# A change to a kernel

A Trainium2 kernel in raw Bass. Each change is traced through the code before it is run; then its result is given, and at the end why.

## The inputs

From the reference program:

~~~python
D_MODEL = 1024
BATCH = 1
SEQ = 1024
DEPTH = 1
DEC_BATCH = 1
DEC_SEQ = 64
PAST_LEN = 512
CHUNK = 64
D_MIX = D_MODEL
D_POOL = D_MIX // 2
D_CONV = D_MIX - D_POOL
POOL_WINDOWS = (2, 4, 8, 16)
N_POOL_GROUPS = len(POOL_WINDOWS)
POOL_GROUP_DIM = D_POOL // N_POOL_GROUPS
POOL_STATE = max(POOL_WINDOWS) - 1
CONV_WIDTH = 31
CONV_STATE = CONV_WIDTH - 1
D_IN = D_POOL + 2 * D_CONV
N_EXPERT_GROUPS = 4
EXPERTS_PER_GROUP = 8
N_EXPERTS = N_EXPERT_GROUPS * EXPERTS_PER_GROUP
TOP_K = 2
D_FF_EXPERT = D_MODEL // 2
MOE_BLOCK = 128
EPS = 1e-6
kernel_name = "hybrid_pool_conformer_hmoe_stream_step"
_drawn_inputs = setup_inputs
def setup_inputs(seed: int = 0) -> dict:
    key = jax.random.key(seed)
    ks = jax.random.split(key, 24)
    f32 = jnp.float32
    nrm = lambda k, shp, s: jax.random.normal(k, shp, f32) * s
    L = DEPTH
    return {
        "x_prompt": nrm(ks[0], (BATCH, SEQ, D_MODEL), 1.0),
        "x_sample": nrm(ks[1], (DEC_BATCH, DEC_SEQ, D_MODEL), 1.0),
        "state_pool": nrm(ks[2], (L, DEC_BATCH, POOL_STATE, D_POOL), 1.0),
        "state_conv": nrm(ks[3], (L, DEC_BATCH, CONV_STATE, D_CONV), 0.5),
        "norm1_g": 1.0 + nrm(ks[4], (L, D_MODEL), 0.02),
        "w_in": nrm(ks[5], (L, D_MODEL, D_IN), D_MODEL ** -0.5),
        "pool_lin": nrm(ks[6], (L, N_POOL_GROUPS, POOL_GROUP_DIM, POOL_GROUP_DIM), POOL_GROUP_DIM ** -0.5),
        "pool_scale": 1.0 + nrm(ks[7], (L, D_POOL), 0.02),
        "conv_dw": nrm(ks[8], (L, CONV_WIDTH, D_CONV), CONV_WIDTH ** -0.5),
        "conv_dw_b": nrm(ks[9], (L, D_CONV), 0.02),
        "conv_ln_g": 1.0 + nrm(ks[10], (L, D_CONV), 0.02),
        "conv_ln_b": nrm(ks[11], (L, D_CONV), 0.02),
        "w_out": nrm(ks[12], (L, D_MIX, D_MODEL), D_MIX ** -0.5),
        "b_out": nrm(ks[13], (L, D_MODEL), 0.02),
        "norm2_g": 1.0 + nrm(ks[14], (L, D_MODEL), 0.02),
        "w_rg": nrm(ks[15], (L, D_MODEL, N_EXPERT_GROUPS), D_MODEL ** -0.5),
        "b_rg": nrm(ks[16], (L, N_EXPERT_GROUPS), 0.01),
        "w_re": nrm(ks[17], (L, N_EXPERT_GROUPS, D_MODEL, EXPERTS_PER_GROUP), D_MODEL ** -0.5),
        "b_re": nrm(ks[18], (L, N_EXPERT_GROUPS, EXPERTS_PER_GROUP), 0.01),
        "w_eg": nrm(ks[19], (L, N_EXPERTS, D_MODEL, D_FF_EXPERT), D_MODEL ** -0.5),
        "w_eu": nrm(ks[20], (L, N_EXPERTS, D_MODEL, D_FF_EXPERT), D_MODEL ** -0.5),
        "w_ed": nrm(ks[21], (L, N_EXPERTS, D_FF_EXPERT, D_MODEL), D_FF_EXPERT ** -0.5),
        "norm_f_g": 1.0 + nrm(ks[22], (D_MODEL,), 0.02),
    }
def setup_inputs(seed=0):
    import zlib
    import numpy as np
    out = dict(_drawn_inputs(seed))
    spreads = {}
    factors = {'conv_ln_g': 13.426,
     'conv_ln_b': 15.115,
     'b_rg': 58.931,
     'b_re': 18.763,
     'norm_f_g': 22.449,
     'pool_scale': 13.129,
     'norm1_g': 2.686,
     'conv_dw_b': 2.741,
     'b_out': 5.922,
     'norm2_g': 6.252}
    for name, (base, spread) in spreads.items():
        noise = np.random.default_rng([zlib.crc32(name.encode()), seed]).standard_normal(out[name].shape)
        drawn = base * np.exp(spread * noise) if base else spread * noise
        out[name] = __import__('jax').numpy.asarray(drawn.astype(out[name].dtype))
    for name, factor in factors.items():
        out[name] = (out[name] * factor).astype(out[name].dtype)
    return out
~~~

## The kernel

This version passes the check below. Parts that the changes do not touch are left out, as marked.

~~~python
from contextlib import ExitStack
import concourse.bass as bass
from concourse import mybir
F32 = mybir.dt.float32
F32R = mybir.dt.float32r
I32 = mybir.dt.int32
U32 = mybir.dt.uint32
ALU = mybir.AluOpType
ACT = mybir.ActivationFunctionType
AX_X = mybir.AxisListType.X
P = 128
BANK = 512
# ... lines 13 to 15 left out
def trunk_kernel(nc, x_prompt, x_sample, state_pool, state_conv, norm1_g, w_in, pool_lin, pool_scale,
                 conv_dw, conv_dw_b, conv_ln_g, conv_ln_b, w_out, b_out, norm2_g, w_rg, b_rg, w_re,
# ... lines 18 to 20 left out
    SEQ, D = x_prompt.shape[1], x_prompt.shape[2]
    DEC = x_sample.shape[1]
    KD = D // P
    PS, DPOOL = state_pool.shape[2], state_pool.shape[3]
    CS, DCONV = state_conv.shape[2], state_conv.shape[3]
    TAPS = CS + 1
    NG = pool_lin.shape[1]
    NC = DCONV // P
    GROUPS, PER = w_re.shape[1], w_re.shape[3]
    E = GROUPS * PER
    FF = w_eg.shape[3]
    KF = FF // P
    T = SEQ + DEC
    NT = -(-T // P)
    ROWS = [min(P, T - t * P) for t in range(NT)]
    BLOCKS = [(0, BANK), (BANK, BANK), (SEQ, DEC)]
# ... lines 37 to 43 stand in the diff
    PAIRS = E // 2
    MAX_PAIRS = NBLK // 2
    ctx = ExitStack()
    with ctx:
        def sb(name, shape, dt=F32):
            return ctx.enter_context(nc.sbuf_tensor(name, shape, dt))
        def sem(name):
            return ctx.enter_context(nc.semaphore(name))
        hm_dram = nc.dram_tensor("hm_scratch", [T, D], F32).ap()
        x2_dram = nc.dram_tensor("x2_scratch", [T, D], F32).ap()
        y2_dram = nc.dram_tensor("y2_scratch", [2 * T, D], F32).ap()
        big = sb("big", [P, 2 * KD * T], F32R)
        ring = sb("ring", [P, 4 * D], F32R)
        hTr = sb("hTr", [P, 2 * FF], F32R)
        xT_h = big[:, 0:KD * T].rearrange("p (k t) -> p k t", k=KD)
        xT_l = big[:, KD * T:2 * KD * T].rearrange("p (k t) -> p k t", k=KD)
        wo_h = big[:, 0:KD * D].rearrange("p (k n) -> p k n", k=KD)
        wo_l = big[:, KD * D:2 * KD * D].rearrange("p (k n) -> p k n", k=KD)
# ... lines 62 to 64 left out
        part_h = [ring[:, s * 2 * D:s * 2 * D + D].rearrange("p (k n) -> p k n", k=KD) for s in range(2)]
        part_l = [ring[:, s * 2 * D + D:(s + 1) * 2 * D].rearrange("p (k n) -> p k n", k=KD) for s in range(2)]
        hT_h = hTr[:, 0:FF].rearrange("p (k n) -> p k n", k=KF)
        hT_l = hTr[:, FF:2 * FF].rearrange("p (k n) -> p k n", k=KF)
        SZ_V, SZ_U, SZ_H = NC * VW, NG * UW, NC * HW_
# ... lines 70 to 74 left out
            return arena[:, at[0] - size:at[0]]
        r_v, r_u, r_h = region(SZ_V), region(SZ_U), region(SZ_H)
        r_s1, r_s2, r_x, r_w, r_t = region(SZ_S1), region(SZ_S2), region(SZ_X), region(SZ_W), region(SZ_T)
        v_ext = r_v.rearrange("p (c t) -> p c t", c=NC)
# ... lines 79 to 89 stand in the diff
        Mx = r_s2[:, D:D + 2 * NT * E].rearrange("p (s e) -> p s e", e=E)
        MS = sb("MS", [P, NT, E])
        prod_t = r_s2[:, D + 2 * NT * E:D + 2 * NT * E + 2 * E].rearrange("p (k e) -> p k e", e=E)
        prod = r_s2[:, 0:2 * NT * E].rearrange("p (s e) -> p s e", e=E)
        assert 2 * T < 4096 and NT == KD + 1 and 2 * KD * (T - D) >= KD * P and SEQ == KD * P
        hots = ([big[:, 2 * KD * D + i * P:2 * KD * D + (i + 1) * P] for i in range(KD)] +
                [hTr[:, i * P:(i + 1) * P] for i in range(KD)] +
                [ring[:, 3 * D + i * P:3 * D + (i + 1) * P] for i in range(2 * NT - 2 * KD)])
        hot_b = ring[:, 2 * D:2 * D + 2 * NT * NBLK].rearrange("p (s b) -> p s b", b=NBLK)
# ... lines 99 to 104 stand in the diff
        xe = xt
        ye = [r_s1[:, 0:D], r_s1[:, D:2 * D]]
        act_t = [r_t[:, 0:FF], r_t[:, FF:2 * FF]]
        hid = [r_s2[:, 0:FF], r_s2[:, FF:2 * FF]]
# ... lines 109 to 116 left out
        mean_w = sb("mean_w", [P, P])
        iota_i = r_s1[:, BANK:BANK + P].bitcast(I32)
        iota = sb("iota", [P, P])
        grp = sb("grp", [P, E])
        tok_i = r_s1[:, BANK + P:BANK + P + 2 * NT].bitcast(I32)
        tokv = sb("tokv", [P, 2 * NT])
        inv_cnt = sb("inv_cnt", [P, PS])
        eps = sb("eps", [P, 1])
        NROW = TAPS + 4 + PS + CS
        rows = r_s1[0:NROW, 0:BANK]
        cols = sb("cols", [P, NC, NROW])
        R_B, R_LG, R_LB, R_SC = TAPS, TAPS + 1, TAPS + 2, TAPS + 3
        R_SP, R_SV = TAPS + 4, TAPS + 4 + PS
        plin = sb("plin", [P, NG, P])
# ... lines 131 to 158 left out
        idx_f = sb("idx_f", [P, 2, NBLK])
        s_idx = sb("s_idx", [P, 1 + NBLK], U32)
        g_idx = sb("g_idx", [P, NBLK + 2], U32)
        cur = sb("cur", [P, 4], U32)
        warm = sb("warm", [P, 1])
        ps = ctx.enter_context(nc.psum_tensor("ps", [P, 8 * BANK], F32))
        def banks(a, n):
            return ps[:, a * BANK:(a + n) * BANK]
        z_ps = [banks(0, 3), banks(3, 3)]
        x_ps = banks(6, 2).rearrange("p (k n) -> p k n", k=KD)
        xa_ps = [x_ps, banks(4, 2).rearrange("p (k n) -> p k n", k=KD)]
        cols_ps = banks(3, 1)[:, 0:NC * NROW].rearrange("p (c r) -> p c r", c=NC)
        st_ps = [banks(6, 1), banks(7, 1)]
        mean_ps = [banks(6, 1), banks(0, 1), banks(1, 1)]
        var_ps = [banks(7, 1), banks(1, 1), banks(0, 1)]
# ... lines 174 to 176 left out
        ix_ps = banks(0, 1)[:, 0:NBLK]
        xe_ps = banks(0, 2).rearrange("p (k n) -> p k n", k=KD)
        gate_ps, up_ps = banks(2, 1), banks(3, 1)
        h_ps = banks(4, 1).rearrange("p (k n) -> p k n", k=KF)
        ye_ps = banks(5, 2)
        const_done = sem("const_done")
# ... lines 183 to 188 stand in the diff
        wh_done, wl_done, z_done, sg_done, v_done, u_done, pad_done = map(sem, (
            "wh_done", "wl_done", "z_done", "sg_done", "v_done", "u_done", "pad_done"))
        conv_step, conv_done, st_tr, st_done, st_out, win_step, d_done, pl_done, yp_done = map(sem, (
            "conv_step", "conv_done", "st_tr", "st_done", "st_out", "win_step", "d_done", "pl_done", "yp_done"))
        mean_done, cen_done, sq_done, var_done, lnsd_done, lnrs_done, nrm_done, mix_done = map(sem, (
            "mean_done", "cen_done", "sq_done", "var_done", "lnsd_done", "lnrs_done", "nrm_done", "mix_done"))
        mh_done, ml_done, out_done, xb_done, x2_done, sum2_done, sd2_done, rs2_done, hm_done = map(sem, (
            "mh_done", "ml_done", "out_done", "xb_done", "x2_done", "sum2_done", "sd2_done", "rs2_done", "hm_done"))
        x2_out = [sem("x2_out0"), sem("x2_out1")]
        hm_out = [sem("hm_out0"), sem("hm_out1")]
        hmtr_done, hmT_done, lg_done, lg_read, rt_step, rt_done, exp_done = map(sem, (
            "hmtr_done", "hmT_done", "lg_done", "lg_read", "rt_step", "rt_done", "exp_done"))
        counted, rk_done, hot_done, ix_done, plan_done, idx_done = map(sem, (
            "counted", "rk_done", "hot_done", "ix_done", "plan_done", "idx_done"))
        raw_in = [sem(f"raw_in{s}") for s in range(6)]
        high_done, low_dve, low_pool, piece_used = map(sem, ("high_done", "low_dve", "low_pool", "piece_used"))
        gath = [sem("gath0"), sem("gath1")]
        scat = [sem("scat0"), sem("scat1")]
        xe_tr, xe_high, xe_low, silu_done, act_done, h_tr, h_high, h_low, ye_done, cur_done, zero_done = map(sem, (
            "xe_tr", "xe_high", "xe_low", "silu_done", "act_done", "h_tr", "h_high", "h_low", "ye_done", "cur_done",
            "zero_done"))
        f_x = [sem(f"f_x{s}") for s in range(FB)]
        f_in = [sem(f"f_in{s}") for s in range(FB)]
        gf_in, f_acc, f_sum, f_sd, f_rs, f_y = map(sem, ("gf_in", "f_acc", "f_sum", "f_sd", "f_rs", "f_y"))
        f_out = [sem(f"f_out{s}") for s in range(FB)]
        prod_done, help_done, win_done, scaled_done, wl_dve = map(sem, (
            "prod_done", "help_done", "win_done", "scaled_done", "wl_dve"))
        sc_all, cur_seen, placed = sem("scattered"), sem("cur_seen"), sem("placed")
        def x_rows(t):
            return x_prompt[0, t * P:(t + 1) * P, :] if t * P < SEQ else x_sample[0, :, :]
        KINDS = [("gate", 0), ("value", 0), ("gate", 1), ("value", 1), ("gate", 2), ("value", 2), ("pool", 3),
                 ("gate", 3), ("value", 3), ("pool", 2), ("pool", 1), ("pool", 0)]
        CHUNKS = [{"pool": 0, "value": DPOOL, "gate": DPOOL + DCONV}[kind] + c * P for kind, c in KINDS]
        NCH = len(CHUNKS)
        POOL_ORDER = [c for kind, c in KINDS if kind == "pool"]
        J = {kc: j for j, kc in enumerate(KINDS)}
# ... lines 225 to 231 stand in the diff
                  (0, "d", 0), (0, "d", 1), (1, "u", 0), (1, "u", 1), (1, "d", 0), (1, "d", 1)]
        NP = len(PIECES)
        POOL_PIECES = (5, 11)
        def low_count(n):
            mine = [m for m in range(NP) if (m in POOL_PIECES) == (n in POOL_PIECES)]
            return (low_pool if n in POOL_PIECES else low_dve), len(mine), mine.index(n) + 1
# ... lines 238 to 252 left out
        def _(sp):
# ... lines 254 to 260 left out
            for src in (conv_dw[0], conv_dw_b, conv_ln_g, conv_ln_b, pool_scale, state_pool[0, 0], state_conv[0, 0]):
                n = src.shape[0]
                sp.dma_start(rows[r0:r0 + n, :], src).then_inc(rows_in, 16)
                r0 += n
            def load_w_in(j):
                if j >= 3:
                    sp.wait_ge(wl_done, j - 2)
                src = w_in[0, :, CHUNKS[j]:CHUNKS[j] + P].rearrange("(k p) n -> p k n", p=P)
                sp.dma_start(w_raw[j % 3].rearrange("p (k n) -> p k n", k=KD), src).then_inc(w_in_s[j % 3], 16)
# ... lines 270 to 275 left out
            for g in range(GROUPS):
                at_g = GROUPS + g * PER
                sp.dma_start(w_rt[:, :, at_g:at_g + PER],
# ... lines 279 to 281 left out
                         b_re[0].rearrange("g e -> (g e)").partition_broadcast(P)).then_inc(consts_in, 16)
            sp.dma_start(g2_bc[:, :], norm2_g[0].partition_broadcast(P)).then_inc(consts_in, 16)
            sp.dma_start(bo_bc[:, :], b_out[0].partition_broadcast(P)).then_inc(consts_in, 16)
# ... lines 285 to 310 stand in the diff
                sp.wait_ge(x2_done, t + 1)
                sp.dma_start(x2_dram[t * P:t * P + ROWS[t], :], xt[t % 2][0:ROWS[t], :]).then_inc(x2_out[t % 2], 16)
                sp.wait_ge(hm_done, t + 1)
# ... lines 314 to 320 left out
            def weights(j, overflow):
# ... lines 322 to 325 left out
                for n, (b, m, half) in enumerate(PIECES):
                    w = {"g": w_eg, "u": w_eu, "d": w_ed}[m]
                    src = w[0, bass.ds(e[b], 1), :, :].rearrange("a (p k) n -> p (a k n)", p=P)
                    wait_low(sp, j, n - 6)
                    sp.dma_start(raw[n % 6], src[:, half * HP:(half + 1) * HP]).then_inc(raw_in[n % 6], 16)
# ... lines 331 to 348 left out
            for t in range(NT):
                sp.wait_ge(f_y, t + 1)
                dst = y_prompt[0, t * P:(t + 1) * P, :] if t * P < SEQ else y_sample[0, :, :]
# ... lines 352 to 356 left out
            sp.wait_ge(st_out, 64)
# ... lines 358 to 360 left out
        def _(act):
            act.sem_inc(high_done, NP)
            act.sem_inc(silu_done, 2)
# ... lines 364 to 377 stand in the diff
                               ACT.Copy).then_inc(xh_done, 1)
            act.wait_ge(const_done, 1)
            for t in range(NT):
# ... lines 381 to 384 left out
                act.activation(junk[0:r, :], xa[t][0:r, :], ACT.Square,
                               accum_out=stat[0:r, 0, t:t + 1]).then_inc(sum1_done, 1)
                act.wait_ge(sum1_done, t + 1)
                act.activation(stat[0:r, 1, t:t + 1], stat[0:r, 0, t:t + 1], ACT.Sqrt, bias=eps[0:r, :],
                               scale=1.0 / D).then_inc(sd1_done, 1)
                if t >= 2:
                    x_high(t - 2)
                if t == 3:
                    act.wait_ge(rows_tr, 1)
                    act.activation(cols[:, :, :], cols_ps, ACT.Copy).then_inc(cols_done, 1)
                if t in (4, 6):
                    w_high(t // 2 - 2)
            x_high(NT - 2)
            x_high(NT - 1)
            def gate(c):
                act.wait_ge(z_done, J["gate", c] + 1)
                if c:
                    act.wait_ge(v_done, c)
                act.activation(sg, z_ps[J["gate", c] % 2][:, 0:T], ACT.Sigmoid).then_inc(sg_done, 1)
            def pool_in(g):
                j = J["pool", g]
                act.wait_ge(z_done, j + 1)
                z = z_ps[j % 2]
                act.activation(u_ext[:, g, PS:PS + SEQ], z[:, 0:SEQ], ACT.Copy)
                act.activation(u_end[:, g, 0, :], z[:, SEQ - PS:SEQ], ACT.Copy)
                act.activation(u_end[:, g, 1, :], z[:, T - PS:T], ACT.Copy)
                act.activation(u_ext[:, g, PS + SEQ + PS:UW], z[:, SEQ:T], ACT.Copy).then_inc(u_done, 1)
            made = [0]
            def products(n):
                a, b = PART["B"]
                for j in range(made[0], made[0] + n):
                    scale = cols[:, HELPED, j:j + 1]
                    if j == 0:
                        act.wait_ge(v_done, HELPED + 1)
                        act.activation(hc[:, HELPED, a:b], v_ext[:, HELPED, a:b], ACT.Identity, scale=scale,
                                       bias=cols[:, HELPED, R_B:R_B + 1]).then_inc(prod_done, 1)
                    else:
                        if j >= 3:
                            act.wait_ge(help_done, j - 1)
                        act.activation(taps_pr[j % 2], v_ext[:, HELPED, a + j:b + j], ACT.Copy,
                                       scale=scale).then_inc(prod_done, 1)
                made[0] += n
            def window_scale(g):
                i = POOL_ORDER.index(g)
                act.wait_ge(win_done, i + 1)
                src = win[g % 2][:, PS:UW]
                act.activation(src, src, ACT.Copy, scale=1.0 / (2 << g)).then_inc(scaled_done, 1)
            def state_rows(s):
# ... lines 433 to 440 stand in the diff
                    pool_in(c)
                if j + 2 < NCH:
                    w_high(j + 2)
# ... lines 444 to 446 left out
                if step_j == 8:
                    window_scale(3)
                if step_j == 11:
                    window_scale(2)
# ... lines 451 to 482 stand in the diff
                for c in range(NC):
# ... lines 484 to 496 stand in the diff
                if t >= 2:
                    act.wait_ge(out_done, t - 1)
                act.activation(part_h[t % 2][:, 0:NG, 0:r], u_ext[:, :, tok:tok + r], ACT.Copy)
                act.activation(part_h[t % 2][:, NG:KD, 0:r], hc[:, :, hc_at(tok):hc_at(tok) + r],
                               ACT.Copy).then_inc(mh_done, 1)
            def hm_turned(t):
# ... lines 503 to 505 left out
                act.activation(hmT[:, :, 0:ROWS[t]], x_ps[:, :, 0:ROWS[t]], ACT.Copy).then_inc(hmT_done, 1)
            act.wait_ge(yp_done, NG)
            mix_high(0)
            mix_high(1)
            for t in range(NT):
# ... lines 511 to 514 left out
                if t in (0, 2):
                    act.wait_ge(var_done, t + 1)
                act.activation(junk[0:r, :], xt[t % 2][0:r, :], ACT.Square,
                               accum_out=stat[0:r, 3, t:t + 1]).then_inc(sum2_done, 1)
                act.wait_ge(sum2_done, t + 1)
                act.activation(stat[0:r, 4, t:t + 1], stat[0:r, 3, t:t + 1], ACT.Sqrt, bias=eps[0:r, :],
                               scale=1.0 / D).then_inc(sd2_done, 1)
# ... lines 522 to 539 left out
            def high(j, n):
                act.wait_ge(raw_in[n % 6], 32 * j + 16 * (n // 6 + 1))
                act.wait_ge(piece_used, NP * j + n + 1 + (NP - 4))
                act.activation(we_h[n % 4], raw[n % 6], ACT.Copy).then_inc(high_done, 1)
            def rows_high(j, b):
                act.wait_ge(xe_tr, 2 * j + 1 + b)
                act.activation(part_h[b], xe_ps, ACT.Copy).then_inc(xe_high, 1)
# ... lines 547 to 550 left out
            def result(j, b):
                act.wait_ge(piece_used, NP * j + (NP + 8, NP)[b])
                act.wait_ge(scat[b], 16 * (j + 1))
                act.activation(ye[b], ye_ps, ACT.Copy).then_inc(ye_done, 1)
# ... lines 555 to 573 left out
            for t in range(NT):
# ... lines 575 to 581 left out
                act.activation(stat[0:r, 1, t:t + 1], stat[0:r, 0, t:t + 1], ACT.Sqrt, bias=eps[0:r, :],
                               scale=1.0 / D).then_inc(f_sd, 1)
        @block.tensor
        def _(pe):
# ... lines 586 to 592 left out
            def turn_x(t):
# ... lines 594 to 597 left out
                for k in range(KD):
                    ins = pe.transpose(xa_ps[t % 2][:, k, 0:r], xa[t][0:r, k * P:(k + 1) * P], ident[0:r, 0:r])
                ins.then_inc(xtr_done, 1)
            def in_proj(j, n):
                tok, w = BLOCKS[n]
                ins = product(z_ps[j % 2][:, tok:tok + w],
                              [(part_h[j % 2][:, k, :], part_l[j % 2][:, k, :], xT_h[:, k, tok:tok + w],
                                xT_l[:, k, tok:tok + w]) for k in range(KD)], True)
                if n == 2:
                    ins.then_inc(z_done, 1)
            def turn_state(s):
                for c in range(NC):
                    if s < 2:
                        end = CS + SEQ if s == 0 else VW
                        ins = pe.transpose(st_ps[s % 2][0:CS, c * P:(c + 1) * P], v_ext[:, c, end - CS:end], ident[:, :])
# ... lines 613 to 618 stand in the diff
                if t == 1:
                    pe.wait_ge(rows_in, 16 * 7)
                    for c in range(NC):
                        ins = pe.transpose(cols_ps[:, c, :], rows[:, c * P:(c + 1) * P], ident[0:NROW, 0:NROW])
                    ins.then_inc(rows_tr, 1)
                if t == per_block + 1:
                    pe.wait_ge(wl_done, 1)
# ... lines 626 to 631 left out
            for j in range(1, NCH):
                pe.wait_ge(wl_done, j + 1)
                if j >= 2:
                    kind, c = KINDS[j - 2]
                    if kind == "gate":
                        pe.wait_ge(sg_done, c + 1)
                    elif kind == "value":
                        pe.wait_ge(v_done, c + 1)
                    else:
# ... lines 641 to 654 stand in the diff
                pe.wait_ge(d_done, i + 1)
                if i >= 2:
                    pe.wait_ge(yp_done, i - 1)
                for n, (tok, w) in enumerate(BLOCKS):
                    off = PS + tok if tok < SEQ else PS + tok + PS
# ... lines 660 to 683 stand in the diff
            def out_proj(t):
# ... lines 685 to 692 stand in the diff
                    c0 = half * BANK
                    ins = product(out_ps[t % 2][0:r, c0:c0 + BANK],
                                  [(part_h[t % 2][:, k, 0:r], part_l[t % 2][:, k, 0:r], wo_h[:, k, c0:c0 + BANK],
                                    wo_l[:, k, c0:c0 + BANK]) for k in range(KD)], True)
                ins.then_inc(out_done, 1)
            def turn_hm(t):
                r = ROWS[t]
                pe.wait_ge(hm_done, t + 1)
# ... lines 701 to 708 stand in the diff
            def logits(t):
                r = ROWS[t]
                pe.wait_ge(hmT_done, t + 1)
                if t:
                    pe.wait_ge(lg_read, t)
                else:
                    pe.wait_ge(lnsd_done, 3)
                for k in range(KD):
                    ins = pe.matmul(lg_ps[0:r, :], hmT[:, k, 0:r], w_rt[:, k, :], start=(k == 0), stop=(k == KD - 1))
# ... lines 718 to 729 left out
            for t in range(NT + 3):
                if t < NT:
                    out_proj(t)
                elif t == NT:
                    pe.sem_inc(piece_used, NP)
                if t == 1:
                    pe.wait_ge(conv_done, 2)
                    pe.wait_ge(help_done, TAPS)
                    ln_mean(1)
                    ln_mean(2)
                if t == 2:
                    pe.wait_ge(cen_done, 3)
# ... lines 742 to 822 left out
        def _(dve):
# ... lines 824 to 835 left out
            def x_low(t):
                r, tok = ROWS[t], t * P
                dve.wait_ge(xh_done, t + 1)
                dve.tensor_tensor(xT_l[:, :, tok:tok + r], xa_ps[t % 2][:, :, 0:r], xT_h[:, :, tok:tok + r].bitcast(F32),
                                  ALU.subtract).then_inc(xl_done, 1)
# ... lines 841 to 848 left out
            def glu(c):
                z = z_ps[J["value", c] % 2]
                dve.wait_ge(sg_done, c + 1)
                dve.wait_ge(z_done, J["value", c] + 1)
                dve.tensor_tensor(v_ext[:, c, CS:CS + SEQ], z[:, 0:SEQ], sg[:, 0:SEQ], ALU.mult).then_inc(conv_step, 1)
# ... lines 854 to 858 left out
            def taps(n, *parts):
                for _ in range(n):
                    for part, c in parts:
                        a, b = PART[part]
                        j = at_tap.get((part, c), 0)
                        if j:
                            dve.wait_ge(conv_step, last[part, c])
                            dve.scalar_tensor_tensor(hc[:, c, a:b], v_ext[:, c, a + j:b + j], cols[:, c, j:j + 1],
                                                     hc[:, c, a:b], ALU.mult, ALU.add).then_inc(conv_step, 1)
                        else:
                            dve.tensor_scalar(hc[:, c, a:b], v_ext[:, c, a:b], cols[:, c, 0:1],
                                              cols[:, c, R_B:R_B + 1], ALU.mult, ALU.add).then_inc(conv_step, 1)
                        steps[0] += 1
                        at_tap[part, c], last[part, c] = j + 1, steps[0]
# ... lines 873 to 875 left out
            taps(21, ("A", 0), ("B", 0))
            glu(1)
            taps(TAPS - 21, ("A", 0), ("B", 0))
            taps(10, ("A", 1))
            glu(2)
            taps(TAPS - 10, ("A", 1), ("A", 2))
            taps(10, ("A", 2), ("B", 2))
            glu(3)
            taps(TAPS, ("A", 3))
            dve.wait_ge(conv_step, steps[0])
            dve.engine_nop().then_inc(conv_done, 1)
            def ln_center(n):
                tok, w = BLOCKS[n]
                y = hc[:, :, hc_at(tok):hc_at(tok) + w]
                dve.wait_ge(mean_done, n + 1)
                dve.tensor_tensor(y, y, mean_ps[n][:, 0:w].unsqueeze(1).to_broadcast([P, NC, w]),
                                  ALU.subtract).then_inc(cen_done, 1)
            def ln_normal(n):
                tok, w = BLOCKS[n]
                y = hc[:, :, hc_at(tok):hc_at(tok) + w]
                dve.wait_ge(lnsd_done, n + 1)
                dve.reciprocal(ln_sd[n], ln_sd[n]).then_inc(lnrs_done, 1)
# ... lines 898 to 912 stand in the diff
                dve.tensor_tensor(part_l[t % 2][:, 0:NG, 0:r], u_ext[:, :, tok:tok + r],
                                  part_h[t % 2][:, 0:NG, 0:r].bitcast(F32), ALU.subtract)
                dve.tensor_tensor(part_l[t % 2][:, NG:KD, 0:r], hc[:, :, hc_at(tok):hc_at(tok) + r],
                                  part_h[t % 2][:, NG:KD, 0:r].bitcast(F32), ALU.subtract).then_inc(ml_done, 1)
# ... lines 917 to 922 left out
            def hm_row(t):
# ... lines 924 to 930 left out
                dve.scalar_tensor_tensor(hm[t % 2][0:r, :].rearrange("p (k q) -> p q k", k=KD),
                                         xt[t % 2][0:r, :].rearrange("p (q k) -> p q k", k=KD), stat[0:r, 5, t:t + 1],
                                         g2_bc[0:r, :].rearrange("p (q k) -> p q k", k=KD),
# ... lines 934 to 991 left out
            step(dve.memset(cum[0][:, :], 0.0))
            step(dve.memset(cum[1][:, :], 0.0))
            step(dve.memset(gdif[:, :, :], 0.0))
# ... lines 995 to 1001 stand in the diff
            for t in range(NT + 3):
                if t < NT:
                    residual(t)
# ... lines 1005 to 1020 left out
            for m in range(2, -(-T // P)):
                step(dve.scalar_tensor_tensor(nb[:, :], rk_n[:, :], float(m * P), nb[:, :], ALU.is_gt, ALU.add))
            step(dve.tensor_copy(cum[0][:, 16:16 + E], nb[:, :]))
            for i, s in enumerate((1, 2, 4, 8, 16)):
                src, dst = cum[i % 2], cum[(i + 1) % 2]
                step(dve.tensor_tensor(dst[:, 16:16 + E], src[:, 16:16 + E], src[:, 16 - s:16 - s + E], ALU.add))
# ... lines 1027 to 1033 left out
            dve.tensor_tensor(hot_b, iota[:, 0:NBLK].unsqueeze(1).to_broadcast([P, 2 * NT, NBLK]),
                              s_b.unsqueeze(2).to_broadcast([P, 2 * NT, NBLK]), ALU.is_equal).then_inc(hot_done, 1)
# ... lines 1036 to 1058 left out
            def low(j, n):
                dve.wait_ge(high_done, NP * (j + 1) + n + 1)
                dve.tensor_tensor(we_l[n % 4], raw[n % 6], we_h[n % 4].bitcast(F32), ALU.subtract).then_inc(low_dve, 1)
            def rows_low(j, b):
                dve.wait_ge(xe_high, 2 * j + 1 + b)
                dve.tensor_tensor(part_l[b], xe_ps, part_h[b].bitcast(F32), ALU.subtract).then_inc(xe_low, 1)
            def hidden(j, b):
                dve.wait_ge(silu_done, 2 * j + 3 + b)
                dve.wait_ge(piece_used, NP * (j + 1) + (4, 10)[b])
                dve.tensor_tensor(hid[b].rearrange("p (k q) -> p q k", k=KF),
                                  act_t[b].rearrange("p (q k) -> p q k", k=KF),
                                  up_ps.rearrange("p (q k) -> p q k", k=KF), ALU.mult).then_inc(act_done, 1)
            def hidden_parts(j, b):
# ... lines 1072 to 1075 left out
                dve.tensor_tensor(hT_l, h_ps, hT_h.bitcast(F32), ALU.subtract).then_inc(h_low, 1)
# ... lines 1077 to 1116 left out
        def _(pool):
# ... lines 1118 to 1129 left out
            pool.memset(mean_w[:, :], 1.0 / DCONV)
            pool.memset(eps[:, :], EPS)
            for g in range(GROUPS):
                pool.memset(grp[:, g * PER:(g + 1) * PER], float(g))
# ... lines 1134 to 1138 left out
            pool.memset(g_idx[:, NBLK:NBLK + 2], int(FAR))
            step(pool.iota(iota_i, pattern=[[1, P]], base=0, channel_multiplier=0))
            step(pool.iota(tok_i, pattern=[[2 * P, NT], [1, 2]], base=1, channel_multiplier=2))
            step(pool.tensor_copy(iota[:, :], iota_i))
            step(pool.tensor_copy(tokv[:, :], tok_i))
# ... lines 1144 to 1154 stand in the diff
            pool.wait_ge(xtr_done, NT)
            for c in range(NC):
                pool.memset(v_ext[:, c, 0:CS], 0.0)
                pool.memset(u_ext[:, c, 0:PS], 0.0)
                pool.tensor_copy(v_ext[:, c, CS + SEQ:CS + SEQ + CS], cols[:, c, R_SV:R_SV + CS])
                step(pool.tensor_copy(u_ext[:, c, PS + SEQ:PS + SEQ + PS], cols[:, c, R_SP:R_SP + PS]))
# ... lines 1161 to 1166 left out
            def windows(g):
                i, w = POOL_ORDER.index(g), 2 << g
                pool.wait_ge(u_done, i + 1)
                src, lo = u_ext[:, g, :], 0
                for d in range(g + 1):
                    s = 1 << d
                    lo += s
                    win_op(pool.tensor_tensor(win[d % 2][:, lo:UW], src[:, lo:UW], src[:, lo - s:UW - s], ALU.add))
                    src = win[d % 2]
                win_op(pool.tensor_tensor(fix[:, g, 0:w - 1], src[:, PS:PS + w - 1], inv_cnt[:, 0:w - 1], ALU.mult))
                win_op(pool.tensor_tensor(fix[:, g, 0:w - 1], fix[:, g, 0:w - 1], u_ext[:, g, PS:PS + w - 1],
                                          ALU.subtract))
                pool.sem_inc(win_done, 1)
            def difference(g):
                i, w = POOL_ORDER.index(g), 2 << g
                pool.wait_ge(scaled_done, i + 1)
                win_op(pool.tensor_tensor(u_ext[:, g, PS:UW], win[g % 2][:, PS:UW], u_ext[:, g, PS:UW], ALU.subtract))
                pool.tensor_copy(u_ext[:, g, PS:PS + w - 1], fix[:, g, 0:w - 1]).then_inc(d_done, 1)
                pool.wait_ge(d_done, i + 1)
            added = [0]
            def additions(n):
                a, b = PART["B"]
                if added[0] == 0:
                    pool.wait_ge(prod_done, 1)
                    pool.sem_inc(help_done, 1)
                for j in range(added[0] + 1, added[0] + n + 1):
                    pool.wait_ge(prod_done, j + 1)
                    pool.wait_ge(help_done, j)
                    pool.tensor_tensor(hc[:, HELPED, a:b], hc[:, HELPED, a:b], taps_pr[j % 2], ALU.add).then_inc(help_done, 1)
                added[0] += n
            for step_j in range(1, NCH):
                if step_j + 1 < NCH:
                    w_low(step_j + 1)
                if step_j in help_n:
                    additions(help_n[step_j])
                if step_j == 7:
                    windows(3)
                if step_j == 8:
                    difference(3)
                if step_j == 10:
                    windows(2)
# ... lines 1208 to 1219 stand in the diff
                r = ROWS[t]
                pool.wait_ge(xt_in[t % 2], 16 * (t // 2 + 1))
                pool.tensor_tensor(xt[t % 2][0:r, :], xt[t % 2][0:r, :], bo_bc[0:r, :], ALU.add).then_inc(xb_done, 1)
            pool.sem_inc(low_pool, len(POOL_PIECES))
# ... lines 1224 to 1231 left out
            last_token, last_row = pool.to_reg(T - 1), pool.to_reg(2 * T - 1)
# ... lines 1233 to 1246 left out
            def low(j, n):
                pool.wait_ge(high_done, NP * (j + 1) + n + 1)
                pool.tensor_tensor(we_l[n % 4], raw[n % 6], we_h[n % 4].bitcast(F32), ALU.subtract).then_inc(low_pool, 1)
# ... lines 1250 to 1291 left out
    sp, sc = inputs["state_pool"].shape, inputs["state_conv"].shape
# ... lines 1293 to 1299 left out
~~~

## The check

Each version is built for the chip and then run in the instruction-level simulator with its race detector on. The run must end, and the outputs must be finite and agree with the reference within bounds. A version can fail by a data race, a semaphore race, a deadlock, NaN or inf, wrong values, a read of memory that it has not written, or a refusal by the build. The simulator fills memory that was never written with NaN and refuses most reads of bytes that still belong to an earlier tile.

## Change 1, to the kernel above

~~~diff
--- before.py
+++ after.py
@@ -37,7 +37,7 @@
     OVERFLOW = (2 * T - 1) // P
     NBLK = E + OVERFLOW
     LB = GROUPS + E
-    assert SEQ == 2 * BANK and NG == NC == 4 and KD == 8 and KF == 4 and PER == 8 and NBLK % 2 == 0
+    assert SEQ == 2 * BANK and NC + DPOOL // P == KD and NG == NC == 4 and KD == 8 and KF == 4 and PER == 8 and NBLK % 2 == 0
     VW = CS + SEQ + CS + DEC
     HW_ = VW - CS
     UW = PS + SEQ + PS + DEC
@@ -79,11 +79,11 @@
         u_ext = r_u.rearrange("p (g t) -> p g t", g=NG)
         hc = r_h.rearrange("p (c t) -> p c t", c=NC)
         win = [r_s1[:, 0:UW], r_s1[:, UW:2 * UW]]
-        ln_sd = [r_s1[:, 0:BANK], r_w[:, 0:BANK], r_w[:, BANK:BANK + DEC]]
+        ln_sd = [win[1][:, 0:BANK], r_w[:, 0:BANK], r_w[:, BANK:BANK + DEC]]
         hm = [r_s1[:, 0:D], r_s1[:, D:2 * D]]
         junk = r_s2[:, 0:D]
         sg = r_s2[:, D:D + T]
-        sq = [r_s2[:, 0:NC * BANK].rearrange("p (c t) -> p c t", c=NC)] * 2 + [
+        sq = [r[:, 0:NC * BANK].rearrange("p (c t) -> p c t", c=NC) for r in (r_x, r_s2)] + [
             r_w[:, D:D + NC * DEC].rearrange("p (c t) -> p c t", c=NC)]
         taps_pr = [r_x[:, s * D:s * D + HW_ - BANK] for s in range(2)]
         states = r_s2[:, 0:4 * BANK].rearrange("p (s n) -> p s n", s=4)
@@ -99,6 +99,7 @@
         xt = [r_x[:, 0:D], r_x[:, D:2 * D]]
         xa = (xt + [r_h[:, i * D:(i + 1) * D] for i in range(4)] + [r_u[:, i * D:(i + 1) * D] for i in range(4)])[:NT]
         w_raw = [r_w[:, s * D:(s + 1) * D] for s in range(3)]
+        wo_raw = w_raw + [r_t]
         g1_bc = r_t
         hmT = r_t.rearrange("p (k n) -> p k n", k=KD)
         raw = [arena[:, s * HP:(s + 1) * HP] for s in range(6)]
@@ -183,6 +184,7 @@
         rows_in, g1_in, consts_in, rows_tr, cols_done = map(sem, ("rows_in", "g1_in", "consts_in", "rows_tr", "cols_done"))
         xt_in = [sem("xt_in0"), sem("xt_in1")]
         xa_in = [sem(f"xa_in{t}") for t in range(NT)]
+        wo_in = [sem(f"wo_in{s}") for s in range(4)]
         w_in_s = [sem(f"w_raw_in{s}") for s in range(3)]
         sum1_done, sd1_done, rs1_done, xs_done, xtr_done, xh_done, xl_done = map(sem, (
             "sum1_done", "sd1_done", "rs1_done", "xs_done", "xtr_done", "xh_done", "xl_done"))
@@ -225,7 +227,8 @@
         PART = {"A": (0, BANK), "B": (BANK, HW_)}
         HELPED = 1
         help_n = {4: 7, 5: 7, 6: 7, 8: 6, 9: TAPS - 1 - 27}
-        DVE_WO = 3
+        DVE_WO = (0, 1, 4, 5, 6)
+        POOL_WO = [k for k in range(KD) if k not in DVE_WO]
         def hc_at(tok):
             return tok if tok < SEQ else tok + CS
         PIECES = [(0, "g", 0), (0, "g", 1), (0, "u", 0), (0, "u", 1), (1, "g", 0), (1, "g", 1),
@@ -285,26 +288,28 @@
             for j in range(3, NCH):
                 load_w_in(j)
             def load_w_out(k):
-                j = NCH + k
                 if k < 3:
-                    sp.wait_ge(wl_done, j - 2)
-                elif k - 3 < DVE_WO:
-                    sp.wait_ge(wl_dve, k - 2)
+                    sp.wait_ge(wl_done, NCH + k - 2)
+                elif k == 3:
+                    sp.wait_ge(xtr_done, NT)
+                elif k - 4 in DVE_WO:
+                    sp.wait_ge(wl_dve, DVE_WO.index(k - 4) + 1)
                 else:
-                    sp.wait_ge(wl_done, NCH + k - 2 - DVE_WO)
-                sp.dma_start(w_raw[j % 3], w_out[0, k * P:(k + 1) * P, :]).then_inc(w_in_s[j % 3], 16)
-            for k in range(3):
+                    sp.wait_ge(wl_done, NCH + POOL_WO.index(k - 4) + 1)
+                sp.dma_start(wo_raw[k % 4], w_out[0, k * P:(k + 1) * P, :]).then_inc(wo_in[k % 4], 16)
+            for k in range(4):
+                load_w_out(k)
+            for k in range(4, KD):
                 load_w_out(k)
             dst = (conv_state_prompt[0, 0], conv_state_sample[0, 0], pool_state_prompt[0, 0], pool_state_sample[0, 0])
             for s in range(4):
                 sp.wait_ge(st_done, s + 1)
                 sp.dma_start(dst[s], states[0:(CS if s < 2 else PS), s, :]).then_inc(st_out, 16)
-            for k in range(3, KD):
-                load_w_out(k)
             def load_residual(t):
                 sp.dma_start(xt[t % 2][0:ROWS[t], :], x_rows(t)).then_inc(xt_in[t % 2], 16)
             sp.wait_ge(xtr_done, NT)
             sp.wait_ge(help_done, TAPS)
+            sp.wait_ge(var_done, 1)
             load_residual(0)
             load_residual(1)
             for t in range(NT):
@@ -364,14 +369,13 @@
             act.sem_inc(ye_done, 2)
             def w_high(j):
                 act.wait_ge(w_in_s[j % 3], 16 * (j // 3 + 1))
-                if j < NCH:
-                    if j >= 2:
-                        act.wait_ge(z_done, j - 1)
-                    out, src = part_h[j % 2], w_raw[j % 3].rearrange("p (k n) -> p k n", k=KD)
-                else:
-                    act.wait_ge(z_done, NCH)
-                    out, src = wo_h[:, j - NCH, :], w_raw[j % 3]
-                act.activation(out, src, ACT.Copy).then_inc(wh_done, 1)
+                if j >= 2:
+                    act.wait_ge(z_done, j - 1)
+                act.activation(part_h[j % 2], w_raw[j % 3].rearrange("p (k n) -> p k n", k=KD), ACT.Copy).then_inc(wh_done, 1)
+            def wo_high(k):
+                act.wait_ge(wo_in[k % 4], 16 * (k // 4 + 1))
+                act.wait_ge(z_done, NCH)
+                act.activation(wo_h[:, k, :], wo_raw[k % 4], ACT.Copy).then_inc(wh_done, 1)
             def x_high(t):
                 act.wait_ge(xtr_done, t + 1)
                 act.activation(xT_h[:, :, t * P:t * P + ROWS[t]], xa_ps[t % 2][:, :, 0:ROWS[t]],
@@ -433,8 +437,29 @@
                 n = CS if s < 2 else PS
                 act.wait_ge(st_tr, s + 1)
                 act.activation(states[0:n, s, :], st_ps[s % 2][0:n, :], ACT.Copy).then_inc(st_done, 1)
+            def pooled(i):
+                g = POOL_ORDER[i]
+                act.wait_ge(pl_done, i + 1)
+                act.activation(u_ext[:, g, 0:T], z_ps[i % 2][:, 0:T], ACT.Copy,
+                               scale=cols[:, g, R_SC:R_SC + 1]).then_inc(yp_done, 1)
+            def ln_square(n):
+                tok, w = BLOCKS[n]
+                act.wait_ge(cen_done, n + 1)
+                if n == 0:
+                    act.wait_ge(help_done, TAPS)
+                if n == 1:
+                    act.wait_ge(st_out, 64)
+                act.activation(sq[n][:, :, 0:w], hc[:, :, hc_at(tok):hc_at(tok) + w], ACT.Square).then_inc(sq_done, 1)
+            def ln_deviation(n):
+                tok, w = BLOCKS[n]
+                act.wait_ge(var_done, n + 1)
+                if n == 0:
+                    act.wait_ge(d_done, NG - 1)
+                act.activation(ln_sd[n], var_ps[n][:, 0:w], ACT.Sqrt, bias=eps[:, :]).then_inc(lnsd_done, 1)
             act.wait_ge(pad_done, 1)
             for j, (kind, c) in enumerate(KINDS):
+                if j == NCH - 1:
+                    ln_square(0)
                 if kind == "gate":
                     gate(c)
                 elif kind == "pool":
@@ -451,32 +476,19 @@
                     act.wait_ge(v_done, NC)
                     state_rows(0)
                     state_rows(1)
+            wo_high(0)
+            wo_high(1)
             window_scale(1)
+            wo_high(2)
+            wo_high(3)
+            ln_deviation(0)
+            window_scale(0)
+            pooled(0)
+            wo_high(4)
+            wo_high(5)
+            pooled(1)
             state_rows(2)
             state_rows(3)
-            for k in range(3):
-                w_high(NCH + k)
-            window_scale(0)
-            def pooled(i):
-                g = POOL_ORDER[i]
-                act.wait_ge(pl_done, i + 1)
-                act.activation(u_ext[:, g, 0:T], z_ps[i % 2][:, 0:T], ACT.Copy,
-                               scale=cols[:, g, R_SC:R_SC + 1]).then_inc(yp_done, 1)
-            for i in range(2):
-                pooled(i)
-                w_high(NCH + 3 + i)
-            def ln_square(n):
-                tok, w = BLOCKS[n]
-                act.wait_ge(cen_done, n + 1)
-                if n == 0:
-                    act.wait_ge(st_out, 64)
-                act.activation(sq[n][:, :, 0:w], hc[:, :, hc_at(tok):hc_at(tok) + w], ACT.Square).then_inc(sq_done, 1)
-            def ln_deviation(n):
-                tok, w = BLOCKS[n]
-                act.wait_ge(var_done, n + 1)
-                if n == 0:
-                    act.wait_ge(d_done, NG)
-                act.activation(ln_sd[n], var_ps[n][:, 0:w], ACT.Sqrt, bias=eps[:, :]).then_inc(lnsd_done, 1)
             def ln_swish(n):
                 tok, w = BLOCKS[n]
                 act.wait_ge(nrm_done, n + 1)
@@ -484,13 +496,11 @@
                     y = hc[:, c, hc_at(tok):hc_at(tok) + w]
                     act.activation(y, y, ACT.Silu, scale=cols[:, c, R_LG:R_LG + 1],
                                    bias=cols[:, c, R_LB:R_LB + 1]).then_inc(mix_done, 1)
-            ln_square(0)
-            for k in range(5, KD):
-                w_high(NCH + k)
-            ln_deviation(0)
+            ln_swish(0)
+            wo_high(6)
+            wo_high(7)
             pooled(2)
             pooled(3)
-            ln_swish(0)
             def mix_high(t):
                 r, tok = ROWS[t], t * P
                 act.wait_ge(mix_done, NC * (min(tok // BANK, 2) + 1))
@@ -613,6 +623,12 @@
                     else:
                         ins = pe.transpose(st_ps[s % 2][0:PS, c * P:(c + 1) * P], u_end[:, c, s - 2, :], ident[:, :])
                 ins.then_inc(st_tr, 1)
+            def ln_mean(n):
+                tok, w = BLOCKS[n]
+                for c in range(NC):
+                    ins = pe.matmul(mean_ps[n][:, 0:w], mean_w[:, :], hc[:, c, hc_at(tok):hc_at(tok) + w],
+                                    start=(c == 0), stop=(c == NC - 1))
+                ins.then_inc(mean_done, 1)
             per_block = BANK // P
             for t in range(NT):
                 turn_x(t)
@@ -641,14 +657,15 @@
                         pe.wait_ge(u_done, POOL_ORDER.index(c) + 1)
                 for n in range(3):
                     in_proj(j, n)
+                    if j == NCH - 1 and n == 0:
+                        pe.wait_ge(conv_done, 1)
+                        pe.wait_ge(st_done, 2)
+                        ln_mean(0)
                 if j == 9:
                     pe.wait_ge(v_done, NC)
                     turn_state(0)
                     turn_state(1)
             pe.wait_ge(u_done, NG)
-            for s in (2, 3):
-                pe.wait_ge(st_done, s - 1)
-                turn_state(s)
             pe.wait_ge(consts_in, 16 * (6 + GROUPS))
             def pool_lin_product(i):
                 g = POOL_ORDER[i]
@@ -660,24 +677,19 @@
                     ins = pe.matmul(z_ps[i % 2][:, tok:tok + w], plin[:, g, :], u_ext[:, g, off:off + w],
                                     start=True, stop=True)
                 ins.then_inc(pl_done, 1)
-            def ln_mean(n):
-                tok, w = BLOCKS[n]
-                for c in range(NC):
-                    ins = pe.matmul(mean_ps[n][:, 0:w], mean_w[:, :], hc[:, c, hc_at(tok):hc_at(tok) + w],
-                                    start=(c == 0), stop=(c == NC - 1))
-                ins.then_inc(mean_done, 1)
             def ln_variance(n):
                 w = BLOCKS[n][1]
                 pe.wait_ge(sq_done, n + 1)
                 for c in range(NC):
                     ins = pe.matmul(var_ps[n][:, 0:w], mean_w[:, :], sq[n][:, c, 0:w], start=(c == 0), stop=(c == NC - 1))
                 ins.then_inc(var_done, 1)
-            pe.wait_ge(conv_done, 1)
-            pe.wait_ge(st_done, 4)
-            ln_mean(0)
+            ln_variance(0)
             pool_lin_product(0)
             pool_lin_product(1)
-            ln_variance(0)
+            pe.wait_ge(cen_done, 1)
+            pe.wait_ge(lnsd_done, 1)
+            turn_state(2)
+            turn_state(3)
             pool_lin_product(2)
             pool_lin_product(3)
             pe.wait_ge(yp_done, NG)
@@ -685,8 +697,8 @@
                 r = ROWS[t]
                 pe.wait_ge(ml_done, t + 1)
                 if t == 0:
-                    pe.wait_ge(wl_done, NCH + KD - DVE_WO)
-                    pe.wait_ge(wl_dve, DVE_WO)
+                    pe.wait_ge(wl_done, NCH + len(POOL_WO))
+                    pe.wait_ge(wl_dve, len(DVE_WO))
                 if t >= 2:
                     pe.wait_ge(x2_done, t - 1)
                 for half in range(2):
@@ -701,8 +713,7 @@
                 if t:
                     pe.wait_ge(hmT_done, t)
                 else:
-                    pe.wait_ge(cen_done, 1)
-                    pe.wait_ge(lnsd_done, 1)
+                    pe.wait_ge(st_done, 4)
                 for k in range(KD):
                     ins = pe.transpose(x_ps[:, k, 0:r], hm[t % 2][0:r, k * P:(k + 1) * P], ident[0:r, 0:r])
                 ins.then_inc(hmtr_done, 1)
@@ -898,15 +909,21 @@
                 dve.wait_ge(lnrs_done, n + 1)
                 dve.wait_ge(cen_done, n + 1)
                 dve.tensor_tensor(y, y, ln_sd[n].unsqueeze(1).to_broadcast([P, NC, w]), ALU.mult).then_inc(nrm_done, 1)
-            taps(7, ("B", 2), ("B", 3))
+            def wo_low(k):
+                dve.wait_ge(wh_done, NCH + k + 1)
+                dve.tensor_tensor(wo_l[:, k, :], wo_raw[k % 4], wo_h[:, k, :].bitcast(F32), ALU.subtract).then_inc(wl_dve, 1)
+            taps(2, ("B", 2), ("B", 3))
             ln_center(0)
-            for k in range(DVE_WO):
-                j = NCH + k
-                dve.wait_ge(wh_done, j + 1)
-                dve.tensor_tensor(wo_l[:, k, :], w_raw[j % 3], wo_h[:, k, :].bitcast(F32), ALU.subtract).then_inc(wl_dve, 1)
-            taps(3, ("B", 2), ("B", 3))
+            taps(4, ("B", 2), ("B", 3))
+            wo_low(0)
+            wo_low(1)
+            taps(2, ("B", 2), ("B", 3))
             ln_normal(0)
-            taps(4, ("B", 2), ("B", 3))
+            wo_low(4)
+            wo_low(5)
+            taps(1, ("B", 2), ("B", 3))
+            wo_low(6)
+            taps(1, ("B", 2), ("B", 3))
             def mix_low(t):
                 r, tok = ROWS[t], t * P
                 dve.wait_ge(mh_done, t + 1)
@@ -995,7 +1012,7 @@
             step(dve.memset(edif[:, :], 0.0))
             mix_low(0)
             mix_low(1)
-            taps(TAPS - 10 - 14, ("B", 2), ("B", 3))
+            taps(TAPS - 10 - 10, ("B", 2), ("B", 3))
             taps(TAPS - (TAPS - 10), ("B", 3))
             dve.wait_ge(conv_step, steps[0])
             dve.engine_nop().then_inc(conv_done, 1)
@@ -1144,11 +1161,12 @@
             pool.sem_inc(const_done, 1)
             def w_low(j):
                 pool.wait_ge(wh_done, j + 1)
-                if j < NCH:
-                    hi, lo, src = part_h[j % 2], part_l[j % 2], w_raw[j % 3].rearrange("p (k n) -> p k n", k=KD)
-                else:
-                    hi, lo, src = wo_h[:, j - NCH, :], wo_l[:, j - NCH, :], w_raw[j % 3]
-                pool.tensor_tensor(lo, src, hi.bitcast(F32), ALU.subtract).then_inc(wl_done, 1)
+                pool.tensor_tensor(part_l[j % 2], w_raw[j % 3].rearrange("p (k n) -> p k n", k=KD),
+                                   part_h[j % 2].bitcast(F32), ALU.subtract).then_inc(wl_done, 1)
+            def wo_low(k):
+                pool.wait_ge(wh_done, NCH + k + 1)
+                pool.tensor_tensor(wo_l[:, k, :], wo_raw[k % 4], wo_h[:, k, :].bitcast(F32),
+                                   ALU.subtract).then_inc(wl_done, 1)
             w_low(0)
             w_low(1)
             pool.wait_ge(cols_done, 1)
@@ -1208,12 +1226,12 @@
                 if step_j == 11:
                     difference(2)
                     windows(1)
+            windows(0)
             difference(1)
-            windows(0)
-            w_low(NCH + DVE_WO)
+            wo_low(POOL_WO[0])
+            wo_low(POOL_WO[1])
             difference(0)
-            for j in range(NCH + DVE_WO + 1, NCH + KD):
-                w_low(j)
+            wo_low(POOL_WO[2])
             pool.wait_ge(consts_in, 16 * (6 + GROUPS))
             uses = [len(range(s, NT, 2)) for s in range(2)]
             for t in range(NT):
~~~

### Trace

1. The hunks in order.
- Assert gains `NC + DPOOL // P == KD` (4+4=8).
- `ln_sd[0]` moves from `r_s1[:, 0:BANK]` to `win[1][:, 0:BANK]`; `sq[0]` moves from `r_s2` to `r_x`, and `sq[1]` stays in `r_s2`.
- `wo_raw` adds `r_t` as a fourth slot, with four semaphores `wo_in`.
- `DVE_WO` becomes (0,1,4,5,6), `POOL_WO` [2,3,7].
- SP: w_out loads over four slots, all issued before the state stores; the residual load also waits `var_done` 1.
- ACT: `w_high` is split and `wo_high` added; `ln_square(0)` moves to j=11; the `st_out` 64 wait moves from n=0 to n=1; `ln_deviation(0)` waits `d_done` 3; the tail is reordered.
- PE: `ln_mean(0)` sits inside projection 11 (bank 6), `ln_variance(0)` is earlier (bank 7), and `turn_state(2)` and `(3)` are later; out_proj and turn_hm waits change.
- DVE: `wo_low` added, taps split again. Pool: `wo_low` added, `windows(0)` before `difference(1)`.

2. Slots of w_out. Load 0 waits `wl_done` 10, which is `w_low(9)`, last user of `w_raw[0]`; loads 1 and 2 wait 11 and 12. Load 3 goes to `r_t`, formerly `g1_bc`, after `xtr_done` NT, when every scaled x row has been transposed. Load 4 waits `wl_dve` 1 (slice 0), load 5 `wl_dve` 2, load 6 `wl_done` 13 (slice 2), load 7 `wl_done` 14 (slice 3). DVE issues 0,1,4,5,6 and Pool 2,3,7, so the indices match. `wo_in[k % 4]` reaches 16 and then 32, with the second load behind the first reader. `r_t` holds KD×128 = 1024 floats, since `hmT` views it so. These closes hold.

3. Does wo_h or wo_l overwrite live x? `big` is last read by projection 11, and `wo_high` waits `z_done` NCH; the lows follow `wh_done`. ACT emits k = 0..7 in order, so NCH+k+1 names the right slice. `out_proj(0)` waits `wl_done` 15 and `wl_dve` 5, which are the totals.

4. Can j=11 lock up? ACT's `ln_square(0)` waits `cen_done` 1, from DVE, from `mean_done` 1, from PE after block 0 of projection 11. PE there waits `conv_done` 1, which needs only earlier values, and `st_done` 2. `state_rows(0)` and `(1)` stand under `if step_j == 11:`. The line that sets `step_j` on ACT is left out. Pool pairs `w_low(step_j + 1)` with ACT's `w_high(j + 2)`, which suggests `step_j = j + 1`, so the rows run at j=10, before the square. With `step_j = j` it would lock. The visible pairing favours no cycle.

5. Is the rest of the chain acyclic? Of the loads, ACT `wo_high(0..3)` needs 0..3 only, besides `z_done` NCH. `window_scale(1)` needs `win_done` 3, which Pool gives in step 11. `ln_deviation(0)` needs `d_done` 3, given by `difference(1)` after `scaled_done` 3. `window_scale(0)` needs `windows(0)`, now issued earlier. `wo_high(4)` needs DVE `wo_low(0)`, emitted before `ln_normal(0)`. `ln_swish(0)` needs `nrm_done` 1, which depends on `ln_deviation(0)`, already behind. Pool's last `wo_low(7)` needs `wh_done` 20, after `ln_swish(0)`. PE's `pool_lin_product(2)` needs `yp_done` 1. No loop appears.

6. `windows(0)` before `difference(1)`: of the `win` buffers g=0 writes only `win[0]`; `difference(1)` reads `win[1]`. `ln_sd[0]` occupies `r_s1` columns 1118..1629, inside `win[1]`, and is written after `d_done` 3. `hm[1]` (1024..2047) is written by DVE later, after `ln_normal(0)` has read it. Separate bytes or ordered uses throughout.

7. PSUM. Bank 6: state transpose 0 is read before `st_done` 1, then the mean, read by `cen_done` 1, then `turn_state(2)` after that wait. Bank 7: `st_done` 2, then the variance, then `lnsd_done` 1, then `turn_state(3)`. `turn_hm(0)` waits `st_done` 4. The bank-by-bank guarding that the Trainium skill's PSUM page asks for is present.

8. `sq[0]` in `r_x`, columns 0..2047, covers `taps_pr`. ACT waits `help_done` TAPS (1+7+7+7+6+3=31), so Pool has read all of them. The residual load waits `var_done` 1, so PE has read `sq[0]`. Taps sum: B2 10+10+11=31, B3 21+10=31.

9. Who still protects `states`? It is `r_s2[:, 0:4 * BANK]`, and SP stores it with `.then_inc(st_out, 16)`. Before, `ln_square(0)` waited `st_out` 64, ahead of everything ACT later put into `r_s2`. Now only `ln_square(1)` waits. But `junk = r_s2[:, 0:D]` covers state rows 0 and 1 (columns 0..1023, partitions 0..29), and ACT writes `junk[0:r, :]` in the residual loop at t=0. The guard there is `if t in (0, 2): act.wait_ge(var_done, t + 1)`, and `var_done` says nothing about the stores.

10. Could `ln_square(1)` come before the t=0 Square? Its call is in left-out lines. Its buffer overlaps `junk`, and the guards stand only at t=0 and t=2; a call before the t=1 Square would leave PE's read of `sq[1]` against the t=1 junk unguarded. The guard at 2 for `var_done` 3 therefore places it after the t=1 Square, so t=0 precedes the `st_out` wait.

11. Is there another path from the stores' completion to ACT? SP issues stores 0..3 and then the residual loads without a `st_out` wait; its own wait is at the end. The chain load, `xt_in`, `xb_done`, `x2_done`, ACT starts from a later DMA of the same queue. The Trainium skill's DMA page says that completion is not FIFO per issuing engine, and that a dependent access should wait on the completion semaphore. It also says that on one SDMA engine and queue a finished later descriptor implies that earlier ones have finished reading. A 30-row store takes 15 engines and a 128-row load all 16, so on silicon the read would likely be over. A detector that orders by semaphores sees no such edge: the stores' read and the Square's write stay unordered. The stores are also later now, behind loads 4..7.

12. Weighing. Slots, counts, PSUM and the wait graph close on the printed lines, apart from ACT's unseen `step_j`. The one open place is the t=0 Square into `junk` against state stores 0 and 1, whose `st_out` wait moved behind it. The forecast is a data race; the doubt is whether the detector credits same-queue read order.

Verdict before the run: it fails with a data race (chance of passing: 40 in 100).

### Result

The version passed the check.

## Why change 1 passed

A near version deadlocked:

~~~text
DeadlockException: Deadlock detected!
simulate(): machine quiescent with 27 timeline(s) still parked — deadlock:
  core 0 I-121: parked on SemWait { wait: SyncWait { sync_type: semaphore, id: 141, ant_name: Some("st_done"), wait_mode: sem_ge_imm, wait_value: Some(3), wait_reg: None }, receive_overhead_ns: 0 }
  core 0 I-2130: parked on SemWait { wait: SyncWait { sync_type: semaphore, id: 151, ant_name: Some("lnsd_done"), wait_mode: sem_ge_imm, wait_value: Some(1), wait_reg: None }, receive_overhead_ns: 29 }
[cut]
~~~

From that version to this one:

~~~diff
--- before.py
+++ after.py
@@ -80,5 +80,5 @@
         hc = r_h.rearrange("p (c t) -> p c t", c=NC)
         win = [r_s1[:, 0:UW], r_s1[:, UW:2 * UW]]
-        ln_sd = [r_s1[:, 0:BANK], r_w[:, 0:BANK], r_w[:, BANK:BANK + DEC]]
+        ln_sd = [win[1][:, 0:BANK], r_w[:, 0:BANK], r_w[:, BANK:BANK + DEC]]
         hm = [r_s1[:, 0:D], r_s1[:, D:2 * D]]
         junk = r_s2[:, 0:D]
@@ -455,5 +455,5 @@
                 act.wait_ge(var_done, n + 1)
                 if n == 0:
-                    act.wait_ge(d_done, NG)
+                    act.wait_ge(d_done, NG - 1)
                 act.activation(ln_sd[n], var_ps[n][:, 0:w], ACT.Sqrt, bias=eps[:, :]).then_inc(lnsd_done, 1)
             act.wait_ge(pad_done, 1)
~~~

ACT issues `ln_deviation(0)` before `window_scale(0)`, so the count it waits for must not depend on that later call. `POOL_ORDER` is 3, 2, 1, 0. The fourth `d_done` comes from `difference(0)`, which waits `pool.wait_ge(scaled_done, i + 1)`, here 4, and the fourth `scaled_done` is `window_scale(0)`. The near version's `act.wait_ge(d_done, NG)` therefore waits on work queued behind itself.

The message fits. `lnsd_done` never reaches 1, and `st_done` stays below 3 because `state_rows(2)` is behind on ACT. The ACT wait itself is likely in the cut lines.

`act.wait_ge(d_done, NG - 1)` removes the cycle: the third `d_done` comes from `difference(1)`. It is safe only together with `win[1][:, 0:BANK]`. In the old place, columns 0 to 511 of `r_s1` belong to `win[0]`, which `windows(0)` writes and `difference(0)` still reads. Columns 1118 to 1629 belong to `win[1]`, last read by `difference(1)`. The old count of 4 was harmless in the earlier kernel because there `window_scale(0)` stood before `ln_deviation(0)`. All of this rule comes from the code. A pass in the simulator shows nothing about a chip; no chip run is given.

The trace in hindsight. Step 11 went wrong. It found the store-to-`junk` order on the page it cited, then set it aside with "A detector that orders by semaphores sees no such edge", a checker rule that nothing printed states. The DMA page says that a completed later descriptor on one engine's queue means earlier ones have finished reading. The four stores use 15 engines each and `load_residual(0)`, 128 rows, all 16, on the same SP queue after them. `pool.wait_ge(xt_in[t % 2], 16 * (t // 2 + 1))` then stands before the residual rows that the t=0 Square reads, so the store's reads are over by then. The stores only read `states`, so no write of theirs hits `junk`. That the detector credits this order is likely, since the version passed; no run isolates it.

Steps 5 and 6 had the deciding place right: `d_done` 3 from `difference(1)`, and `ln_sd[0]` inside `win[1]`. Step 12 went wrong with step 11: it carried the unstated checker rule into a forecast of a data race.

To carry over. When a call moves ahead of another on an in-order engine, check that the semaphore count it waits for does not come from the call it overtook, and that its buffer is free at the lower count.
